# A change to a kernel

A Trainium2 kernel in Tile. Each change is traced through the code before it is run; then its result is given, and at the end why.

## The inputs

From the reference program:

~~~python
D_MODEL = 1024
BATCH = 1
SEQ = 1024
DEPTH = 1
D_CONV = D_MODEL
CONV_A_WIDTH = 3
GDN_HEADS = D_MODEL // 128
HEAD_K = 128
HEAD_V = 128
KEY_DIM = GDN_HEADS * HEAD_K
VAL_DIM = GDN_HEADS * HEAD_V
CONV_QKV_WIDTH = 5
N_DIR = 2
CHUNK = 64
NORM_EPS = 1e-6
L2_EPS = 1e-6
SPLITS = (D_CONV, D_CONV, D_CONV, D_CONV,
          KEY_DIM, KEY_DIM, VAL_DIM, VAL_DIM,
          N_DIR * GDN_HEADS, N_DIR * GDN_HEADS,
          D_MODEL, D_MODEL)
N_IN = sum(SPLITS)
kernel_name = "hybrid_conv_gdn_bidir_adaln"
_drawn_inputs = setup_inputs
def setup_inputs(seed: int = 0) -> dict:
    key = jax.random.key(seed)
    ks = jax.random.split(key, 16)
    f32 = jnp.float32
    x = jax.random.normal(ks[0], (BATCH, SEQ, D_MODEL), f32)
    c = jax.random.normal(ks[1], (BATCH, D_MODEL), f32)
    w_ada = jax.random.normal(ks[2], (DEPTH, D_MODEL, 3 * D_MODEL), f32) * D_MODEL ** -0.5
    b_ada = jax.random.normal(ks[3], (DEPTH, 3 * D_MODEL), f32) * 0.02
    norm_w = 1.0 + 0.01 * jax.random.normal(ks[4], (DEPTH, D_MODEL), f32)
    w_in = jax.random.normal(ks[5], (DEPTH, D_MODEL, N_IN), f32) * D_MODEL ** -0.5
    conv_a_w = jax.random.normal(ks[6], (DEPTH, CONV_A_WIDTH, D_CONV), f32) * CONV_A_WIDTH ** -0.5
    conv_qkv_w = jax.random.normal(ks[7], (DEPTH, CONV_QKV_WIDTH, 2 * KEY_DIM + VAL_DIM), f32) * CONV_QKV_WIDTH ** -0.5
    a_log = jnp.log(jax.random.uniform(ks[8], (DEPTH, N_DIR, GDN_HEADS), f32, 1.0, 16.0))
    dt = jnp.exp(jax.random.uniform(ks[9], (DEPTH, N_DIR, GDN_HEADS), f32,
                                    float(np.log(1e-3)), float(np.log(1e-1))))
    dt_bias = dt + jnp.log(-jnp.expm1(-dt))
    gdn_norm_w = 1.0 + 0.01 * jax.random.normal(ks[10], (DEPTH, HEAD_V), f32)
    w_pa = jax.random.normal(ks[11], (DEPTH, D_CONV, D_MODEL), f32) * D_CONV ** -0.5
    w_pb = jax.random.normal(ks[12], (DEPTH, VAL_DIM, D_MODEL), f32) * VAL_DIM ** -0.5
    w_o = jax.random.normal(ks[13], (DEPTH, D_MODEL, D_MODEL), f32) * D_MODEL ** -0.5
    final_norm_w = 1.0 + 0.01 * jax.random.normal(ks[14], (D_MODEL,), f32)
    return {"x": x, "c": c, "w_ada": w_ada, "b_ada": b_ada, "norm_w": norm_w, "w_in": w_in,
            "conv_a_w": conv_a_w, "conv_qkv_w": conv_qkv_w, "a_log": a_log, "dt_bias": dt_bias,
            "gdn_norm_w": gdn_norm_w, "w_pa": w_pa, "w_pb": w_pb, "w_o": w_o,
            "final_norm_w": final_norm_w}
def setup_inputs(seed=0):
    import zlib
    import numpy as np
    out = dict(_drawn_inputs(seed))
    spreads = {}
    factors = {'norm_w': 5.217, 'gdn_norm_w': 64.0, 'final_norm_w': 33.173, 'a_log': 8.0, 'dt_bias': 8.0}
    for name, (base, spread) in spreads.items():
        noise = np.random.default_rng([zlib.crc32(name.encode()), seed]).standard_normal(out[name].shape)
        drawn = base * np.exp(spread * noise) if base else spread * noise
        out[name] = __import__('jax').numpy.asarray(drawn.astype(out[name].dtype))
    for name, factor in factors.items():
        out[name] = (out[name] * factor).astype(out[name].dtype)
    return out
~~~

## The kernel

This version passes the check below. Parts that the changes do not touch are left out, as marked.

~~~python
from contextlib import ExitStack, contextmanager
import concourse.bass as bass
import concourse.tile as tile
from concourse import mybir
from concourse._compat import with_exitstack
from concourse.masks import make_identity
F32 = mybir.dt.float32
F32R = mybir.dt.float32r
AF = mybir.ActivationFunctionType
ALU = mybir.AluOpType
PSUM = bass.MemoryType.PSUM
DRAM = bass.MemoryType.DRAM
P = 128
T = 1024
KT = 8
H = 8
NC = 8
EPS = 1e-6
NEG = -1.0e4
A_BG, A_CG, A_X, A_Z, Q0, K0, V0, Z0, G_A, G_B = (8 * i for i in range(10))
RESERVE = 8
PELOG = []
class Op:
    def __init__(self, engine, issue, cost, extra, table, prio, seq):
        self.engine, self.issue, self.cost, self.extra, self.table = engine, issue, cost, extra, table
        self.key, self.ready, self.left, self.after = (prio, seq), 0.0, 0, []
class Slot:
    def __init__(self):
        self.read = self.write = self.fill = 0.0
        self.reads, self.writes, self.fills = [], [], []
class Scheduler:
    HOP = 0.1
    def __init__(self, pe):
        self.pe, self.t, self.prio, self.seq = pe, 0.0, 2, 0
        self.where, self.count, self.slots = {}, {}, {}
        self.free, self.queue, self.table, self.waiting = {}, {}, None, 0
        self.done, self.held = set(), set()
    @contextmanager
    def priority(self, n):
        before, self.prio = self.prio, n
        yield
        self.prio = before
    def next_slot(self, pool, tag, bufs):
        return id(pool), tag, self.count.get((id(pool), tag), 0) % bufs
    def place(self, ap, pool, tag, bufs):
        self.where[ap.tensor.name] = self.next_slot(pool, tag, bufs)
        self.count[id(pool), tag] = self.count.get((id(pool), tag), 0) + 1
        return ap
    def parts(self, ap):
        name = ap.tensor.name
        slot = self.where.get(name, name)
# ... lines 52 to 54 left out
        return [self.slots.setdefault((slot, i), Slot()) for i in range(p, p + (ap.shape[0] + 31) // 32)]
# ... lines 56 to 58 left out
    def record(self, engine, issue, outs, ins, cost, extra, table, fill):
        op = Op(engine, issue, cost, extra, table, self.prio, self.seq)
        self.seq += 1
        op.reads = [s for ap in ins for s in self.parts(ap)]
        op.writes = [s for ap in outs for s in self.parts(ap)]
        op.fill = fill
        deps = set()
        for s in op.reads:
            op.ready = max(op.ready, s.write, s.fill)
            deps.update(s.writes, s.fills)
        for s in op.writes:
            op.ready = max(op.ready, s.read, s.fill)
            deps.update(s.reads, s.fills)
            if fill:
                op.ready = max(op.ready, s.write)
                deps.update(s.writes)
        op.left = len(deps)
        for d in deps:
            d.after.append(op)
        for s in op.reads:
            s.reads.append(op)
        for s in op.writes:
            (s.fills if fill else s.writes).append(op)
        self.waiting += 1
        if not op.left:
            self.queue.setdefault(engine, []).append(op)
    def issue(self, op, at):
        load = 1.28 if op.table and op.table != self.table else 0.0
        self.table = op.table or self.table
        op.issue()
        self.free[op.engine] = at + op.cost + load
        end = at + op.cost + load + op.extra + self.HOP
# ... lines 91 to 93 left out
        for s in op.writes:
            if op.fill:
                s.fills.remove(op)
                s.fill = max(s.fill, end)
# ... lines 98 to 100 left out
        for d in op.after:
            d.left -= 1
            d.ready = max(d.ready, end)
            if not d.left:
                self.queue.setdefault(d.engine, []).append(d)
        self.waiting -= 1
    def can(self, outs, ins):
        r = 0.0
        for ap in ins:
            for s in self.parts(ap):
                if s.writes or s.fills:
                    return None
                r = max(r, s.write, s.fill)
        for ap in outs:
            for s in self.parts(ap):
                if s.reads or s.fills:
                    return None
                r = max(r, s.read, s.fill)
        return r
    def ready(self, what, *a):
        if what == "need":
            return 0.0 if a[0] in self.done else None
        if what == "tile":
            return 0.0 if self.clear(self.next_slot(a[0], a[2], a[4])) else None
        if what == "bank":
            slot = self.next_slot(a[0], "b", 2)
            if slot in self.held or not self.clear(slot):
                return None
            r = self.can([], a[2])
            return None if r is None else max([r] + [self.slots[slot, i].read for i in range(4) if (slot, i) in self.slots])
        if what in ("matmul", "transpose"):
            return self.can([a[0]], a[1])
        return 0.0
    def step(self, stream):
        what, a, back = stream[1][0], stream[1][1:], None
        if what == "bank":
            slot = self.next_slot(a[0], "b", 2)
            self.held.add(slot)
            back = self.place(a[0].tile([P, 512], F32, tag="b", name=a[1]), a[0], "b", 2)
        elif what == "tile":
            pool, shape, tag, name, bufs, dtype = a
            back = self.place(pool.tile(shape, dtype, tag=tag, name=name, bufs=bufs), pool, tag, bufs)
        elif what == "free":
            self.held.discard(self.where[a[0].tensor.name])
        elif what == "mark":
            self.done.add(a[0]); print("MARK %.1f"%self.t, a[0])
        elif what in ("matmul", "transpose"):
            out, ins, kw = a
# ... lines 149 to 156 stand in the diff
                for s in self.parts(ap):
                    s.read = max(s.read, self.t)
        try:
            stream[1] = stream[0].send(back)
            return True
        except StopIteration:
            return False
    def run(self, streams):
        live = [[g, next(g)] for g in streams]
        while live or self.waiting:
            again = True
            while again:
                again = False
                for s in list(live):
                    while s[1][0] in ("need", "tile", "free", "mark") and self.ready(*s[1]) is not None:
                        again = True
                        if not self.step(s):
                            live.remove(s)
                            break
            best = pick = engine = None
            for e, ops in self.queue.items():
                if ops:
                    at = max(self.free.get(e, 0.0), min(op.ready for op in ops))
                    if best is None or at < best:
                        best, engine = at, e
            first = None
            for s in live:
                r = self.ready(*s[1])
                if r is not None and (first is None or r < first):
                    first, pick = r, s
                    if r <= self.t:
                        break
            if pick is not None and (engine is None or max(self.t, first) < best):
                if first > self.t + 0.5:
                    print("JUMP %.1f -> %.1f"%(self.t, first), [(z[0].__name__, z[0].gi_frame.f_locals.get('h'), z[1][0], (z[1][1] if z[1][0]=='need' else getattr(z[1][1],'name','')), self.ready(*z[1])) for z in live if z[1][0]!='need' or z[0].__name__=='fill'])
                self.t = max(self.t, first)
                if not self.step(pick):
                    live.remove(pick)
            else:
                if engine is None:
                    print("DEAD", self.t, self.waiting)
                    for z in live: print(z[0].__name__, z[0].gi_frame.f_locals.get('h'), [getattr(q,'name',q) for q in z[1]][:6])
                assert engine is not None, "streams wait for each other"
                op = min((op for op in self.queue[engine] if op.ready <= best), key=lambda op: op.key)
                self.queue[engine].remove(op)
                self.issue(op, best)
class Engine:
    def __init__(self, sched, name, engine):
        self._sched, self._name, self._engine = sched, name, engine
    def cost(self, op, outs, ins):
        n = outs[0].free_size() / 1000.0
        if self._name == "dma":
            return max(0.46, min(outs[0].nbytes(), ins[0].nbytes()) / 360e3), 2.2
        if self._name == "act":
            return 0.07 + 0.83 * n + 0.09 * (len(ins) > 1) + 0.09 * (len(outs) > 1), 0.0
        if self._name == "pool":
            return (0.1 + 2.2 * n if "tensor" in op else 0.04 + 0.7 * n), 0.0
        fast = op in ("tensor_copy", "tensor_scalar", "memset") and ins and ins[0].space != PSUM
        return 0.07 + 0.06 * (op == "scalar_tensor_tensor") + (0.52 if fast else 1.04) * n, 0.0
    def __getattr__(self, op):
        real = getattr(self._engine, op)
        def call(*args, **kw):
            aps = [x for x in args if isinstance(x, bass.AP)]
            outs = aps[:1] + [kw[k] for k in ("out", "accum_out") if k in kw]
            ins = aps[1:] + [v for k, v in kw.items() if k not in ("out", "accum_out") and isinstance(v, bass.AP)]
            outs = [o for o in outs if o is not None]
            table = next((x for x in args if x in (AF.Silu, AF.Exp, AF.Sigmoid)), None) if self._name == "act" else None
            cost, extra = self.cost(op, outs, ins)
            self._sched.record(self._name, lambda: real(*args, **kw), outs, ins, cost, extra, table, op == "memset")
        return call
@with_exitstack
def block(ctx: ExitStack, tc: tile.TileContext, x, cT, wada, badaT, nwT, win, wab, cva, cvq,
          alog, dtb, gnw, wpa, wpb, wo, fnw, out, dbg=None):
    nc = tc.nc
    sched = Scheduler(nc.tensor)
    V, S, G, Q = (Engine(sched, n, e) for n, e in (("dve", nc.vector), ("act", nc.scalar), ("pool", nc.gpsimd),
# ... lines 233 to 236 left out
    wp = pool("wp", 2)
    dr = pool("dr", 1, space=DRAM)
    pp = pool("pp", 2, space=PSUM)
    pg = pool("pg", 2, space=PSUM)
    pc = pool("pc", 2, space=PSUM)
    po = pool("po", 2, space=PSUM)
# ... lines 243 to 248 left out
    cvq_t = cp.tile([P, 24, 5], F32, name="cvq_t")
    cva_t = cp.tile([P, 8, 3], F32, name="cva_t")
    gnw_t = cp.tile([P, 1], F32, name="gnw_t")
    sc_t = cp.tile([P, KT], F32, name="sc_t")
    badaT_t = cp.tile([P, 24], F32, name="badaT_t")
# ... lines 254 to 259 left out
    def mm(out, lhsT, rhs, **kw):
        return "matmul", out, (lhsT, rhs), kw
    def tr(out, in_):
        return "transpose", out, (in_, ident), {}
    def get(pl, name, *deps):
        return "bank", pl, name, deps
    def free(ps):
        return "free", ps
    def tile_of(pl, shape, tag, name, bufs, dtype=F32):
        return "tile", pl, shape, tag, name, bufs, dtype
    def urgent():
        return sched.priority(0)
    def kmul(ps, w, k, half):
        wh, wl = (t[:, ch(k)] for t in w)
        sl = ch(half, 512)
# ... lines 275 to 281 stand in the diff
        for q in range(2):
            raw = yield tile_of(wp, [P, 512], "wraw", f"wr_{name}_{q}", 2)
            with sched.priority(1):
                Q.dma_start(raw, src[:, ch(q, 512)])
                S.activation(hi[:, ch(q, 512)], raw, AF.Copy)
                G.tensor_tensor(lo[:, ch(q, 512)], raw, hi[:, ch(q, 512)].bitcast(F32), ALU.subtract)
        weights[name] = hi, lo
        yield "mark", ("w", name)
    def loader(i=0, n=None):
        while n is None or i < n:
            yield "need", ("want", i)
            if wanted[i] is None:
                return
            yield from load_weights(wp, *wanted[i])
            i += 1
    def want(src, name):
        wanted.append(None if src is None else (src, name))
        return "mark", ("want", len(wanted) - 1)
    ctx.enter_context(tc.manual_schedule(engines={nc.tensor.engine}))
    hctx = ctx.enter_context(ExitStack())
    hp = hctx.enter_context(tc.tile_pool(name="hp", bufs=1))
    hhi = [hp.tile([P, T], F32R, name=f"hhi{k}") for k in range(KT)]
    hlo = [hp.tile([P, T], F32R, name=f"hlo{k}") for k in range(KT)]
    gctx = ctx.enter_context(ExitStack())
    gctx.enter_context(tc.manual_schedule(engines={e.engine for e in (nc.vector, nc.scalar, nc.gpsimd, nc.sync)}))
# ... lines 307 to 311 left out
    G.affine_select(out=maskF, in_=maskF, pattern=[[1, P]], compare_op=ALU.is_ge, fill=NEG,
                    base=0, channel_multiplier=-1)
    G.affine_select(out=maskB, in_=maskB, pattern=[[-1, P]], compare_op=ALU.is_ge, fill=NEG,
# ... lines 315 to 320 left out
    rows = gc_.tile([P, 512], F32R, name="rows")
    selc = gc_.tile([P, 64], F32R, name="selc")
    gcm = gc_.tile([P, 16, NC], F32, name="gcm")
    beta = gc_.tile([P, 16, NC], F32, name="beta")
    exps = gc_.tile([P, 3, 16, NC], F32, name="exps")
    negeg = gc_.tile([P, 16, NC], F32, name="negeg")
    eg, esuf, gl = exps[:, 0], exps[:, 1], exps[:, 2]
    with tc.tile_pool(name="st", bufs=1) as st:
        cT_t = st.tile([P, KT], F32, name="cT_t")
# ... lines 330 to 339 stand in the diff
        triB = st.tile([P, P], F32, name="triB")
        G.affine_select(out=triF, in_=ones, pattern=[[1, P]], compare_op=ALU.is_ge, fill=0.0,
                        base=0, channel_multiplier=-1)
        G.affine_select(out=triB, in_=ones, pattern=[[-1, P]], compare_op=ALU.is_ge, fill=0.0,
                        base=0, channel_multiplier=1)
        lowh = st.tile([P, P], F32, name="lowh")
        G.affine_select(out=lowh, in_=ones, pattern=[[0, P]], compare_op=ALU.is_ge, fill=0.0,
                        base=63, channel_multiplier=-1)
        triFc = st.tile([P, P], F32, name="triFc")
        triBc = st.tile([P, P], F32, name="triBc")
        sufF = st.tile([P, P], F32, name="sufF")
        sufB = st.tile([P, P], F32, name="sufB")
        V.tensor_tensor(triFc, triF, lowh, ALU.subtract)
        V.tensor_tensor(sufF, ones, triF, ALU.subtract)
        V.tensor_tensor(sufB, ones, triB, ALU.subtract)
        V.tensor_tensor(triBc, lowh, sufB, ALU.subtract)
        for half in range(2):
            b = 64 * half
            V.tensor_tensor(selc[:, 32 * half : 32 * half + 32], ident[:, b : b + 32],
# ... lines 359 to 370 stand in the diff
        mod = st.tile([P, 16], F32, name="mod")
        wabr = st.tile([P, KT, 32], F32, name="wabr")
        Q.dma_start(wabr, wab)
        wab1 = st.tile([P, KT, P], F32R, name="wab1")
        wab2 = st.tile([P, KT, P], F32R, name="wab2")
        G.memset(wab1.bitcast(F32), 0.0)
        G.memset(wab2.bitcast(F32), 0.0)
        S.activation(wab1[:, :, 0:32], wabr, AF.Copy)
        S.activation(wab2[:, :, 0:32], wabr, AF.Copy)
        V.tensor_tensor(wab1[:, :, 32:64], wabr, wab1[:, :, 0:32].bitcast(F32), ALU.subtract)
# ... lines 381 to 402 stand in the diff
                    if nb % 3 == 2:
                        S.activation(dst, srcp, AF.Copy)
                    else:
# ... lines 406 to 422 stand in the diff
                    V.scalar_tensor_tensor(acc, ws[0][:, d, :], sc_t[:, d : d + 1], acc, ALU.mult, ALU.add)
                t = ws[1]
                for d in range(KT):
# ... lines 426 to 457 stand in the diff
                for half in range(2):
                    banks.append((yield get(pl, f"{name}_{half}")))
            for k in range(KT):
                yield "need", ("h", k)
                for half in range(2):
# ... lines 463 to 472 stand in the diff
            for i in range(2):
                for half in range(2):
# ... lines 475 to 498 stand in the diff
            V.tensor_scalar(beta, beta, 1.0, None, ALU.add)
            V.reciprocal(beta, beta)
            V.scalar_tensor_tensor(ax, xs, -1.0, xs, ALU.mult, ALU.min)
            S.activation(e_, ax, AF.Exp)
            V.tensor_scalar(z_, e_, 2.0, None, ALU.add)
            V.reciprocal(z_, z_)
            V.tensor_tensor(z_, z_, e_, ALU.mult)
            V.tensor_tensor(z2, z_, z_, ALU.mult)
            V.tensor_scalar(pl, z2, 1.0 / 15, None, ALU.mult)
            for o in (13, 11, 9, 7, 5, 3):
                V.scalar_tensor_tensor(pl, pl, 1.0 / o, z2, ALU.add, ALU.mult)
            V.scalar_tensor_tensor(pl, pl, 1.0, z_, ALU.add, ALU.mult)
            V.tensor_scalar(xs, xs, 0.0, None, ALU.max)
            V.scalar_tensor_tensor(xs, pl, 2.0, xs, ALU.mult, ALU.add)
            yield free(abp)
            V.tensor_tensor(g, xs, ea[:, :, None].to_broadcast([P, 16, NC]), ALU.mult)
            tab = yield get(pg, "tab", g)
            gf, gb = (g[:, 8 * d : 8 * d + 8, :].rearrange("p a c -> p (a c)") for d in range(2))
            for i, (mf, mb) in enumerate(((triFc, triBc), (triF, triB), (sufF, sufB), (ones, ones))):
                yield mm(tab[:, 128 * i : 128 * i + 64], mf, gf)
                yield mm(tab[:, 128 * i + 64 : 128 * i + 128], mb, gb)
            V.tensor_copy(gcm.rearrange("p a c -> p (a c)"), tab[:, 0:128])
            S.activation(exps.rearrange("p k a c -> p (k a c)"), tab[:, 128:512], AF.Exp)
            V.tensor_scalar(negeg, eg, -1.0, None, ALU.mult)
# ... lines 523 to 529 stand in the diff
                V.tensor_copy(gpads[0][:, :, o : o + 8], g[:, 0:8, :].rearrange("p a c -> p c a"))
                V.tensor_copy(gpads[1][:, :, o + 8 : o + 16], g[:, 8:16, :].rearrange("p a c -> p c a"))
                V.tensor_copy(gpads[2][:, :, o + 16 : o + 32], eg.rearrange("p a c -> p c a"))
            ps = yield get(pg, "rows_ps", *gpads)
            for half in range(2):
                for cc in range(4):
                    c = 4 * half + cc
                    slot = ps[64 * half : 64 * half + 64, P * cc : P * cc + P]
                    yield mm(slot, gpads[0][:, c, :], triFc, start=True, stop=False)
                    yield mm(slot, gpads[1][:, c, :], triBc, start=False, stop=False)
                    yield mm(slot, gpads[2][:, c, :], ident, start=False, stop=True)
            S.activation(rows, ps, AF.Copy)
# ... lines 542 to 548 stand in the diff
    def big(tag, name, bufs=1):
        return tile_of(gp, [P, T], tag, name, bufs)
    def product_of(name, half):
        ps = yield get(pp, f"pp_{name}_{half}", weights[name][0])
        for k in range(KT):
            yield from kmul(ps, weights[name], k, half)
        return ps
    def conv5(xp, ct, dst):
        V.tensor_scalar(dst, xp[:, 0:T], cvq_t[:, ct, 0:1], None, ALU.mult)
        for j in range(1, 5):
            V.scalar_tensor_tensor(dst, xp[:, j : j + T], cvq_t[:, ct, j : j + 1], dst, ALU.mult, ALU.add)
        S.activation(dst, dst, AF.Silu)
    npad = [0]
    tiles = {}
    def conv(h, name, ct0, tag, bufs, ready=None):
        xp = xpads[npad[0] % 2]
        npad[0] += 1
        for half in range(2):
            if ready is None or ready:
                ps = ready[half] if ready else (yield from product_of(f"{name}{h}", half))
                with urgent():
                    S.activation(xp[:, 2 + 512 * half : 514 + 512 * half], ps, AF.Copy)
                yield free(ps)
        dst = yield big(tag, f"{name}T{h}", bufs)
        conv5(xp, ct0 + h, dst)
        tiles[name, h] = dst
        yield "mark", (name, h)
    def sigmoid(name, j, dst_d):
        xp = xpads[npad[0] % 2]
        npad[0] += 1
        for half in range(2):
            ps = yield from product_of(f"{name}{j}", half)
            with urgent():
                S.activation(xp[:, 2 + 512 * half : 514 + 512 * half], ps, AF.Sigmoid)
            yield free(ps)
        Q.dma_start(dst_d[j], xp[:, 2 : T + 2])
    def silu_z(h):
        sz = yield big("tmp", f"sz{h}", 2)
        for half in range(2):
            ps = yield from product_of(f"z{h}", half)
            with urgent():
                S.activation(sz[:, ch(half, 512)], ps, AF.Silu)
            yield free(ps)
        tiles["z", h] = sz
        yield "mark", ("z", h)
    def sel(i, half):
        return selc[:, i + 32 * half : i + 32 * half + 1].to_broadcast([P, P])
    ghead = {}
    def prep_k(h):
        yield ("need", ("k", h))
        if h >= 2:
            yield ("need", ("chain_e", h - 2))
        kT = tiles["k", h]
        ktok = yield big("ktok", f"ktok{h}", 2)
        kss = yield tile_of(gp, [P, 5, NC], "kss", f"kss{h}", 2)
        cols = yield tile_of(gp, [P, 3, 2, NC], "cols", f"cols{h}", 2)
        junk = yield tile_of(gp, [P, P], "sqj", f"sqj{h}", 1)
        D = []
        for d in range(2):
            D.append((yield big(f"D{d}", f"D{d}_{h}", 2)))
        N = []
# ... lines 610 to 612 left out
        for half in range(2):
# ... lines 614 to 639 left out
        for half in range(2):
# ... lines 641 to 675 left out
    def prep_q(h):
# ... lines 677 to 679 left out
        kT, D, junk = gh["kT"], gh["D"], gh["junk"]
        qT = tiles["q", h]
        qss = yield tile_of(gp, [P, 3, NC], "qss", f"qss{h}", 2)
        qg = [(yield big("qg0", f"qg0_{h}", 2)), qT]
        for half in range(2):
# ... lines 685 to 691 left out
        for half in range(2):
# ... lines 693 to 712 left out
        for half in range(2):
# ... lines 714 to 721 left out
    def chain(h):
# ... lines 723 to 726 left out
        kT, ktok, A, N, N3, Vb, bk, wk = (gh[n] for n in ("kT", "ktok", "A", "N", "N3", "Vb", "bk", "wk"))
# ... lines 728 to 804 left out
        def omul(c, lt, rt):
            first = sum(seen[4 * (c // 4) : 4 * (c // 4) + 4]) == 0
# ... lines 807 to 809 left out
        for n in range(NC):
# ... lines 811 to 823 left out
            for d, c in enumerate(cs):
                yield mm(cb[d][:, 128:256], U[d][:, ch(c)], rr[d])
                if n < NC - 1:
                    with urgent():
                        vw[d] = yield tile_of(gp, [P, P], f"vw{d}", f"vw{h}_{d}_{n}", 1)
                        S.activation(vw[d], cb[d][:, 128:256], AF.Copy, scale=wk[:, d, c : c + 1])
            with urgent():
                for d, c in enumerate(cs):
                    vn[d] = yield tile_of(gp, [P, P], f"vn{d}", f"vn{h}_{d}_{n}", 1)
                    S.activation(vn[d], cb[d][:, 128:256], AF.Copy, scale=bk[:, d, c : c + 1])
            if n < NC - 1:
                for d, c in enumerate(cs):
                    yield mm(cb[d][:, 256:384], ktok[:, ch(c)], vw[d])
                    with urgent():
                        sn = yield tile_of(gp, [P, P], f"S{d}", f"S{h}_{d}_{n}", 2)
                        if n:
                            V.scalar_tensor_tensor(sn, St[d], gl[:, 8 * d + h, c : c + 1], cb[d][:, 256:384],
                                                   ALU.mult, ALU.add)
# ... lines 842 to 846 left out
        for d in range(2):
            yield free(cb[d])
        oss = yield tile_of(gp, [P, 3, NC], "oss", f"oss{h}", 2)
        os_ = vp
        for half in range(2):
            S.activation(os_[:, ch(half, 512)], ob[half], AF.Copy)
            yield free(ob[half])
        for c in range(NC):
            S.activation(junk, os_[:, ch(c)], AF.Square, accum_out=oss[:, 0, c : c + 1])
        V.scalar_tensor_tensor(oss[:, 1], oss[:, 0], 1.0 / 128, qss[:, 1], ALU.mult, ALU.mult)
        V.tensor_scalar(oss[:, 1], oss[:, 1], EPS, None, ALU.add)
# ... lines 858 to 860 left out
        for c in range(NC):
            V.tensor_scalar(os_[:, ch(c)], os_[:, ch(c)], oss[:, 2, c : c + 1], None, ALU.mult)
        yield ("mark", ("chain_e", h))
        yield ("mark", ("chain", h))
    def head_out(h):
        yield ("need", ("chain", h))
        yield ("need", ("z", h))
        sz, os_ = tiles["z", h], ghead[h]["vp"]
        for half in range(2):
            ps = yield get(po, f"otp{h}_{half}", os_)
            for cc in range(4):
                yield tr(ps[:, ch(cc)], os_[:, ch(4 * half + cc)])
            V.scalar_tensor_tensor(sz[:, ch(half, 512)], ps, gnw_t[:, 0:1], sz[:, ch(half, 512)], ALU.mult, ALU.mult)
            yield free(ps)
        Q.dma_start(yb_d[h], sz)
        yield ("mark", ("out", h))
    def fill():
        jobs = []
# ... lines 879 to 886 stand in the diff
        gates = [(G_A + j, f"ga{j}", sigmoid("ga", j, sga_d), []) for j in range(8)]
        gates += [(G_B + j, f"gb{j}", sigmoid("gb", j, sgb_d), []) for j in range(8)]
        def choose():
            if jobs and (not gates or len(gates) <= RESERVE or all(n in sched.done for n in jobs[0][3])):
                return jobs.pop(0)
# ... lines 892 to 899 stand in the diff
            for n in job[3]:
                yield "need", n
            yield "need", ("w", job[1])
# ... lines 903 to 909 stand in the diff
        return pl.tile([P, 512], F32, tag="b", name=name)
    def wtile(src, name):
        with tc.high_priority():
            hi = wp.tile([P, KT * P], F32R, tag="whi", name=f"wh_{name}")
            lo = wp.tile([P, KT * P], F32R, tag="wlo", name=f"wl_{name}")
            for q in range(2):
                raw = wp.tile([P, 512], F32, tag="wraw", name=f"wr_{name}_{q}")
                Q.dma_start(raw, src[:, ch(q, 512)])
                S.activation(hi[:, ch(q, 512)], raw, AF.Copy)
                G.tensor_tensor(lo[:, ch(q, 512)], raw, hi[:, ch(q, 512)].bitcast(F32), ALU.subtract)
        return hi, lo
    def product(w, mhi, mlo, half, name):
        ps = bank(pp, f"pp_{name}_{half}")
        for k in range(KT):
# ... lines 924 to 927 left out
            PE.matmul(ps, wl, mhi[k][:, sl], start=False, stop=k == KT - 1)
# ... lines 929 to 931 left out
    yhi = [yp.tile([P, T], F32R, name=f"yhi{k}") for k in range(KT)]
    ylo = [yp.tile([P, T], F32R, name=f"ylo{k}") for k in range(KT)]
    with tc.tile_pool(name="ap", bufs=2, reuse_waits="tile") as ap:
# ... lines 935 to 938 left out
        for j in range(8):
            xp = axp[j % 2]
            bg = ap.tile([P, T], F32, tag="bg", name=f"bg{j}", bufs=1)
            w = wtile(win[A_BG + j], f"bg{j}")
            for half in range(2):
                ps = product(w, hhi, hlo, half, f"bg{j}")
                with tc.high_priority():
                    S.activation(bg[:, ch(half, 512)], ps, AF.Copy)
            w = wtile(win[A_X + j], f"ax{j}")
            for half in range(2):
                ps = product(w, hhi, hlo, half, f"ax{j}")
                V.tensor_tensor(xp[:, 1 + 512 * half : 513 + 512 * half], ps, bg[:, ch(half, 512)], ALU.mult)
            acc = ap.tile([P, T], F32, tag="acc", name=f"acc{j}", bufs=2)
            V.tensor_scalar(acc, xp[:, 0:T], cva_t[:, j, 0:1], None, ALU.mult)
            for i in range(1, 3):
                V.scalar_tensor_tensor(acc, xp[:, i : i + T], cva_t[:, j, i : i + 1], acc, ALU.mult, ALU.add)
            w = wtile(win[A_CG + j], f"cg{j}")
            for half in range(2):
                ps = product(w, hhi, hlo, half, f"cg{j}")
                V.tensor_tensor(acc[:, ch(half, 512)], ps, acc[:, ch(half, 512)], ALU.mult)
            sz = ap.tile([P, T], F32, tag="az", name=f"az{j}", bufs=1)
            w = wtile(win[A_Z + j], f"az{j}")
            for half in range(2):
                ps = product(w, hhi, hlo, half, f"az{j}")
                with tc.high_priority():
                    S.activation(sz[:, ch(half, 512)], ps, AF.Silu)
            V.tensor_tensor(acc, acc, sz, ALU.mult)
            S.activation(yhi[j], acc, AF.Copy)
            V.tensor_tensor(ylo[j], acc, yhi[j].bitcast(F32), ALU.subtract)
# ... lines 968 to 972 left out
    with tc.tile_pool(name="bs", bufs=2, reuse_waits="tile") as bs:
# ... lines 974 to 995 left out
                raw = wp.tile([P, 512], F32, tag="wraw", name=f"wor{n}_{k}")
# ... lines 997 to 1005 left out
    with tc.tile_pool(name="ms", bufs=1, reuse_waits="tile", side="right") as ms:
# ... lines 1007 to 1020 left out
    ep = ctx.enter_context(tc.tile_pool(name="ep", bufs=1, reuse_waits="tile"))
# ... lines 1022 to 1024 left out
    psm = bank(pc, "psg")
    gcol = ep.tile([P, KT], F32, name="gcol")
    for j in range(8):
        wt = ep.tile([P, KT, P], F32, tag="wadag", name=f"wadag{j}", bufs=3)
# ... lines 1029 to 1032 left out
    for half in range(2):
        ps = bank(pg, f"gbc{half}")
# ... lines 1035 to 1061 left out
def layout(inputs):
    import numpy as np
    def f(name):
        return np.asarray(inputs[name])
# ... lines 1066 to 1071 left out
    wada = f("w_ada")[0]
# ... lines 1073 to 1090 left out
def build(nc, arrays, dbg=None, **kw):
    aps = {n: nc.dram_tensor(f"in_{n}", a.shape, mybir.dt.from_np(a.dtype), kind="ExternalInput").ap()
# ... lines 1093 to 1104 left out
~~~

## The check

Each version is built for the chip and then run in the instruction-level simulator with its race detector on. The run must end, and the outputs must be finite and agree with the reference within bounds. A version can fail by a data race, a semaphore race, a deadlock, NaN or inf, wrong values, a read of memory that it has not written, or a refusal by the build. The simulator fills memory that was never written with NaN and refuses most reads of bytes that still belong to an earlier tile. Tile gives a tile its slot at its first write; tiles of one tag take their slots in the order in which the code first writes them, while other ready work may be reordered; a deadlock over slots is found when the kernel is built. The race detector takes semaphore waits and drains, with what follows from them, as order. Queue order serves between TensorE's matmuls and transposes, except in the row-tile case below; on another engine it does not order a compute instruction's write after an earlier compute instruction's read, whatever the distance. It also counts as data races, when nothing orders them, two engines on one PSUM bank and 32-partition quadrant, reads included; two matmuls from different row tiles of one tiling mode into one bank and quadrant; and two Pool instructions in which different Q7 cores both read or both write the same 16 partitions, the cores being counted from each operand's start partition. A wait on an engine's compute instruction covers its earlier compute instructions. Most reads of SBUF or PSUM bytes last written under another tensor's name are refused, padding included.

## Change 1, to the kernel above

~~~diff
--- before.py
+++ after.py
@@ -149,8 +149,7 @@
             getattr(self.pe, what)(out, *ins, **kw)
             n = ins[1].free_size() if what == "matmul" else P
             passes = 2 if what == "transpose" else 4 if ins[1].dtype == F32 else 1
-            PELOG.append(self.t)
-            self.t += n * passes / 2400.0 + 0.003
+            self.t += max(n, ins[0].shape[0]) * passes / 2400.0 + 0.003
             for s in self.parts(out):
                 s.write = max(s.write, self.t + self.HOP)
             for ap in ins:
@@ -275,7 +274,7 @@
         yield mm(ps, wh, hhi[k][:, sl], start=k == 0, stop=False)
         yield mm(ps, wh, hlo[k][:, sl], start=False, stop=False)
         yield mm(ps, wl, hhi[k][:, sl], start=False, stop=k == KT - 1)
-    weights, wanted = {}, []
+    weights, wanted, early = {}, [], {}
     def load_weights(pl, src, name, tag="w"):
         hi = yield tile_of(pl, [P, KT * P], f"{tag}hi", f"wh_{name}", 2, F32R)
         lo = yield tile_of(pl, [P, KT * P], f"{tag}lo", f"wl_{name}", 2, F32R)
@@ -330,10 +329,9 @@
         nw_t = st.tile([P, KT], F32, name="nw_t")
         alog_t = st.tile([P, 16], F32, name="alog_t")
         dtb_t = st.tile([P, 16], F32, name="dtb_t")
-        for t, src in ((cT_t, cT), (badaT_t, badaT), (nw_t, nwT), (cvq_t, cvq), (cva_t, cva), (gnw_t, gnw)):
-            Q.dma_start(t, src)
-        Q.dma_start(alog_t, alog.to_broadcast([P, 16]))
-        Q.dma_start(dtb_t, dtb.to_broadcast([P, 16]))
+        with urgent():
+            Q.dma_start(cT_t, cT)
+            S.activation(sc_t, cT_t, AF.Silu)
         ones = st.tile([P, P], F32, name="ones")
         G.memset(ones, 1.0)
         triF = st.tile([P, P], F32, name="triF")
@@ -359,12 +357,8 @@
                             ident[:, b + 32 : b + 64], ALU.add)
         selab = st.tile([64, 32], F32, name="selab")
         V.tensor_tensor(selab, ident[0:64, 0:32], ident[0:64, 32:64], ALU.add)
-        S.activation(sc_t, cT_t, AF.Silu)
         ea = st.tile([P, 16], F32, name="ea")
-        S.activation(ea, alog_t, AF.Exp)
-        V.tensor_scalar(ea, ea, -1.0, None, ALU.mult)
         bp1 = st.tile([P, KT], F32, name="bp1")
-        V.tensor_scalar(bp1, badaT_t[:, 8:16], 1.0, None, ALU.add)
         ones_c = ones[:, 0:1]
         xnT = st.tile([P, KT, T], F32, name="xnT")
         junk = st.tile([P, T], F32, name="junk")
@@ -381,22 +375,28 @@
         def norm_x():
             xts = []
             def load(t):
-                xt = yield tile_of(st, [P, T], "xt", f"xt{t}", 4)
+                xt = yield tile_of(st, [P, T], "xt", f"xt{t}", 8)
                 xts.append(xt)
-                rs = yield tile_of(st, [P, 4], "rs", f"rs{t}", 4)
+                rs = yield tile_of(st, [P, 4], "rs", f"rs{t}", 8)
                 with urgent():
                     Q.dma_start(xt, x[0, ch(t), :])
                     S.activation(junk, xt, AF.Square, accum_out=rs[:, 0:1])
                     V.tensor_scalar(rs[:, 1:2], rs[:, 0:1], 1.0 / T, EPS, ALU.mult, ALU.add)
                     G.tensor_tensor(rs[:, 2:3], rs[:, 1:2], neg_half[:, 0:1], ALU.pow)
                     V.tensor_scalar(xt, xt, rs[:, 2:3], None, ALU.mult)
-            for t in range(4):
+            for t in range(8):
                 yield from load(t)
+            for t, src in ((badaT_t, badaT), (nw_t, nwT), (cvq_t, cvq), (cva_t, cva), (gnw_t, gnw)):
+                Q.dma_start(t, src)
+            Q.dma_start(alog_t, alog.to_broadcast([P, 16]))
+            Q.dma_start(dtb_t, dtb.to_broadcast([P, 16]))
+            V.tensor_scalar(bp1, badaT_t[:, 8:16], 1.0, None, ALU.add)
+            yield "mark", "x loads"
             nb = 0
             for t in range(8):
                 xt = xts[t]
                 for q in range(2):
-                    ps = yield get((pg, pp, pc, po)[nb % 4], f"xtp{t}_{q}", xt)
+                    ps = yield get((pp, pc, po)[nb % 3], f"xtp{t}_{q}", xt)
                     for k in range(4):
                         yield tr(ps[:, ch(k)], xt[:, ch(4 * q + k)])
                     dst, srcp = xnT[:, 4 * q : 4 * q + 4, ch(t)], ps.rearrange("p (k t) -> p k t", k=4)
@@ -406,17 +406,20 @@
                         V.tensor_copy(dst, srcp)
                     yield free(ps)
                     nb += 1
-                if t + 4 < 8:
-                    yield from load(t + 4)
+                yield "mark", ("x", t)
             yield "mark", "x"
         def modulate():
-            accs = []
+            yield "need", "x loads"
+            loaded = {}
+            psm = yield get(pg, "psm")
             def load(k):
                 ws = []
                 for j, col in ((0, 8 + k), (1, k)):
-                    wt = yield tile_of(st, [P, KT, P], "wada", f"wada{k}_{j}", 4)
+                    if k < 4:
+                        yield "need", ("x", 2 * k + j)
+                    wt = yield tile_of(st, [P, T], "xt", f"wada{k}_{j}", 8)
                     Q.dma_start(wt, wada[col])
-                    ws.append(wt)
+                    ws.append(wt.rearrange("p (d c) -> p d c", d=KT))
                 acc = yield tile_of(st, [P, P], "acc", f"acc{k}", 3)
                 V.tensor_scalar(acc, ws[0][:, 0, :], sc_t[:, 0:1], None, ALU.mult)
                 for d in range(1, KT):
@@ -426,32 +429,36 @@
                     S.activation(t[:, d, :], t[:, d, :], AF.Copy, scale=sc_t[:, d : d + 1])
                 for n in (4, 2, 1):
                     G.tensor_tensor(t[:, 0:n], t[:, 0:n], t[:, n : 2 * n], ALU.add)
-                accs.append((acc, t[:, 0]))
+                loaded[k] = acc, t[:, 0]
             for k in range(2):
                 yield from load(k)
-            yield "need", "x"
-            psm = yield get(pg, "psm")
             for k in range(KT):
                 if k + 2 < KT:
                     yield from load(k + 2)
                 for j in range(2):
-                    yield mm(psm[:, 2 * k + j : 2 * k + j + 1], accs[k][j], ones[:, 0:1])
-                V.scalar_tensor_tensor(mod[:, 2 * k : 2 * k + 1], psm[:, 2 * k : 2 * k + 1], bp1[:, k : k + 1],
-                                       nw_t[:, k : k + 1], ALU.add, ALU.mult)
-                V.tensor_tensor(mod[:, 2 * k + 1 : 2 * k + 2], psm[:, 2 * k + 1 : 2 * k + 2],
-                                badaT_t[:, k : k + 1], ALU.add)
-                xk = xnT[:, k, :]
-                V.tensor_scalar(xk, xk, mod[:, 2 * k : 2 * k + 1], mod[:, 2 * k + 1 : 2 * k + 2], ALU.mult, ALU.add)
-                S.activation(hhi[k], xk, AF.Copy)
-                V.tensor_tensor(hlo[k], xk, hhi[k].bitcast(F32), ALU.subtract)
+                    col = psm[:, 2 * k + j : 2 * k + j + 1]
+                    yield mm(col, loaded[k][j], ones[:, 0:1])
+                with urgent():
+                    V.scalar_tensor_tensor(mod[:, 2 * k : 2 * k + 1], psm[:, 2 * k : 2 * k + 1], bp1[:, k : k + 1],
+                                           nw_t[:, k : k + 1], ALU.add, ALU.mult)
+                    V.tensor_tensor(mod[:, 2 * k + 1 : 2 * k + 2], psm[:, 2 * k + 1 : 2 * k + 2],
+                                    badaT_t[:, k : k + 1], ALU.add)
+                yield "mark", ("mod", k)
+            yield free(psm)
+        def hidden():
+            yield "need", "x"
+            for k in range(KT):
+                yield "need", ("mod", k)
+                with urgent():
+                    xk = xnT[:, k, :]
+                    V.tensor_scalar(xk, xk, mod[:, 2 * k : 2 * k + 1], mod[:, 2 * k + 1 : 2 * k + 2], ALU.mult, ALU.add)
+                    S.activation(hhi[k], xk, AF.Copy)
+                    V.tensor_tensor(hlo[k], xk, hhi[k].bitcast(F32), ALU.subtract)
                 yield "mark", ("h", k)
-            yield free(psm)
         abTs = []
         def first_products():
             for n, name in ((K0, "k0"), (Q0, "q0")):
                 yield from load_weights(st, win[n], name, "f")
-            yield want(win[V0], "v0")
-            yield want(win[K0 + 1], "k1")
             yield "need", "x"
             banks = []
             for pl, name in ((po, "ab"), (pc, "k0"), (pp, "q0")):
@@ -463,10 +470,14 @@
                     sl = ch(half, 512)
                     yield mm(banks[half], wab1[:, k, :], hhi[k][:, sl], start=k == 0, stop=False)
                     yield mm(banks[half], wab2[:, k, :], hlo[k][:, sl], start=False, stop=k == KT - 1)
+                if k == 4:
+                    yield want(win[V0], "v0")
+                if k == 6:
+                    yield want(win[K0 + 1], "k1")
                 for i, name in ((2, "k0"), (4, "q0")):
                     for half in range(2):
                         yield from kmul(banks[i + half], weights[name], k, half)
-            abT = yield tile_of(st, [P, T], "xt", "abT", 4)
+            abT = yield tile_of(st, [P, T], "xt", "abT", 8)
             abTs.append(abT[0:64])
             for half in range(2):
                 V.tensor_copy(abT[0:64, ch(half, 512)], banks[half][0:64, :])
@@ -475,24 +486,28 @@
                     S.activation(xpads[i][:, 2 + 512 * half : 514 + 512 * half], banks[2 + 2 * i + half], AF.Copy)
             for ps in banks:
                 yield free(ps)
+            yield want(win[Q0 + 1], "q1")
             yield "mark", "ab"
-        v0 = []
-        def next_product():
+        def next_products():
             yield "need", "ab"
-            yield "need", ("w", "v0")
-            for half in range(2):
-                ps = yield get(pp, f"v0_{half}")
-                v0.append(ps)
-                for k in range(KT):
-                    yield from kmul(ps, weights["v0"], k, half)
+            for name, pl in (("v0", pc), ("k1", po)):
+                yield "need", ("w", name)
+                early[name] = []
+                for half in range(2):
+                    ps = yield get(pl, f"{name}_{half}")
+                    early[name].append(ps)
+                    for k in range(KT):
+                        yield from kmul(ps, weights[name], k, half)
         def decays():
             yield "need", "ab"
+            S.activation(ea, alog_t, AF.Exp)
+            V.tensor_scalar(ea, ea, -1.0, None, ALU.mult)
             abT = abTs[0]
             abp = yield get(pg, "abp", abT)
             for c in range(NC):
                 yield mm(abp[:, 32 * c : 32 * c + 32], abT[:, P * c : P * c + P], selab)
             abv = abp[:, 0:256].rearrange("p (c d) -> p d c", c=NC)
-            sp = (yield tile_of(st, [P, T], "xt", "sp", 4)).rearrange("p (i a c) -> p i a c", i=8, c=NC)
+            sp = (yield tile_of(st, [P, T], "xt", "sp", 8)).rearrange("p (i a c) -> p i a c", i=8, c=NC)
             xs, ax, e_, z_, z2, pl, g = (sp[:, i] for i in range(7))
             V.tensor_tensor(xs, abv[:, 0:16, :], dtb_t[:, :, None].to_broadcast([P, 16, NC]), ALU.add)
             S.activation(beta, abv[:, 16:32, :], AF.Exp, scale=-1.0)
@@ -523,7 +538,7 @@
             yield free(tab)
             gpads = []
             for i in range(3):
-                gpad = yield tile_of(st, [P, T], "xt", f"gpad{i}", 4)
+                gpad = yield tile_of(st, [P, T], "xt", f"gpad{i}", 8)
                 gpads.append(gpad[:, 0:512].rearrange("p (c k) -> p c k", c=NC))
                 G.memset(gpads[i], 0.0)
             for o in (0, 32):
@@ -542,7 +557,7 @@
             for b in (32, 96):
                 V.tensor_tensor(rows[b : b + 32], ps[b : b + 32, :], rows[b : b + 32].bitcast(F32), ALU.subtract)
             yield free(ps)
-        sched.run([norm_x(), modulate(), first_products(), decays(), next_product(), loader(0, 2)])
+        sched.run([modulate(), hidden(), norm_x(), first_products(), decays(), next_products(), loader(0, 3)])
     gp = gctx.enter_context(tc.tile_pool(name="gp", bufs=1, reuse_waits="tile"))
     E2 = gp.tile([P, 32, 32], F32, name="E2")
     et2 = gp.tile([P, 256], F32, name="et2")
@@ -879,8 +894,9 @@
         for h in range(H):
             if h > 1:
                 jobs.append((K0 + h, f"k{h}", conv(h, "k", 8, "kT", 3), [("chain_e", h - 3)] if h >= 3 else []))
+            if h > 1:
+                jobs.append((Q0 + h, f"q{h}", conv(h, "q", 0, "qT", 3), [("chain_e", h - 3)] if h >= 3 else []))
             if h:
-                jobs.append((Q0 + h, f"q{h}", conv(h, "q", 0, "qT", 3), [("chain_e", h - 3)] if h >= 3 else []))
                 jobs.append((V0 + h, f"v{h}", conv(h, "v", 16, "tmp", 2), [("pq", h - 1)]))
                 jobs.append((Z0 + h - 1, f"z{h - 1}", silu_z(h - 1), [("out", h - 2)] if h > 1 else []))
         jobs.append((Z0 + H - 1, f"z{H - 1}", silu_z(H - 1), [("out", H - 2)]))
@@ -892,8 +908,9 @@
             return gates.pop(0) if gates else None
         yield from conv(0, "k", 8, "kT", 3, [])
         yield from conv(0, "q", 0, "qT", 3, [])
-        yield from conv(0, "v", 16, "tmp", 2, v0)
-        job = K0 + 1, "k1", conv(1, "k", 8, "kT", 3), []
+        yield from conv(0, "v", 16, "tmp", 2, early["v0"])
+        yield from conv(1, "k", 8, "kT", 3, early["k1"])
+        job = Q0 + 1, "q1", conv(1, "q", 0, "qT", 3), []
         while job:
             after = choose()
             yield want(*((win[after[0]], after[1]) if after else (None, None)))
@@ -903,7 +920,7 @@
             yield from job[2]
             job = after
     sched.run([chain(h) for h in range(H)] + [head_out(h) for h in range(H)]
-              + [f(h) for h in range(H) for f in (prep_k, prep_q)] + [fill(), loader(2)])
+              + [f(h) for h in range(H) for f in (prep_k, prep_q)] + [fill(), loader(3)])
     gctx.close()
     V, S, G, Q, PE = nc.vector, nc.scalar, nc.gpsimd, nc.sync, nc.tensor
     def bank(pl, name):
~~~

### Trace

1. Hunks in order.
   - `step`: `PELOG` append dropped, matmul cost model widened.
   - `early` dict added.
   - Setup: `cT_t` is loaded and `sc_t` computed up front; six constants, `alog_t`, `dtb_t`, `ea`, `bp1` move.
   - `norm_x`: tag `xt` goes to 8 slots, `rs` to 8; banks rotate over `pp, pc, po`; marks `"x loads"` and `("x", t)`.
   - `modulate`: weights move from tag `wada` (4) to `xt` (8); `psm` is taken early in `pg`; the hidden-state part moves to `hidden`.
   - `first_products`: `want` v0 at k=4, k1 at k=6, and a new `want` q1 at the end.
   - `next_products`: v0 in `pc`, k1 in `po`.
   - `decays`: `ea` here, slots 8.
   - Run lists: `loader(0, 3)`, then `loader(3)`.
   - `fill`: k1 taken from `early`, q1 the first real job.

2. Constants. Are they written before they are read? `norm_x` records the DMAs, then `bp1`, then `"x loads"`. `modulate` opens with `yield "need", "x loads"`, so `bp1`, `nw_t`, `badaT_t` are recorded first. `alog_t` is read after `"ab"`, which follows `"x"`. `cvq_t` is read in the second run. `sc_t` is recorded before all of its readers. All closed.

3. Tag `xt`. Space: before 4 x 4 KiB `xt` plus 4 x 4 KiB `wada`, now 8 x 4 KiB; only `rs` grows, by little. Slots: xt0..7 take 0..7. wada0_0 takes slot 0 after `("x", 0)`, wada0_1 slot 1 after `("x", 1)`, wada3_1 slot 7 after `("x", 7)`. By each mark the transposes of that tile have been emitted. wada4_0 takes slot 0 again, from `load(4)` at k=2, after the k=0 matmuls; wada7_1 takes slot 7 at k=5, after the k=3 matmuls. `abT` is request 24, slot 0; `sp` 1; gpads 2, 3, 4. No live tile is displaced here.

4. `Q.dma_start(wt, wada[col])` now has a [P, 1024] destination where it had [P, 8, 128]. Byte counts agree at 512 KiB. The shape of `wada` is in left-out lines of `layout`, so whether a builder shape check objects is not decided by the printed code.

5. Banks. `psm` holds one `pg` slot until `yield free(psm)`; `abp` takes the other, `tab` the first, `rows_ps` the second. `norm_x` uses no `pg` bank. Its 16 banks split 6/5/5 and each is freed. `first_products` then holds both slots of `po`, `pc` and `pp`, and frees all six. v0 takes `pc`, k1 takes `po`; `conv(0, "v", ...)` and `conv(1, "k", ...)` free them in the second run without needing another bank. xpads: k0 uses 0, q0 1, v0 0, k1 1; these agree with the fills in `first_products`. Each `psm` matmul starts afresh and its two columns are read as data; `first_mm` clears bits, not data, as the Trainium skill's PSUM page states.

6. Weight slots. `load_weights` asks `tile_of(pl, ..., f"{tag}hi", ..., 2, F32R)`: two slots in `wp`. Requests: v0 slot 0, k1 slot 1, q1 slot 0. Question: have v0's matmuls been emitted when q1 takes slot 0? `first_products` ends with `yield want(win[Q0 + 1], "q1")` and then `yield "mark", "ab"`. `next_products` begins with `yield "need", "ab"`. Hence not one of v0's 48 matmuls exists when q1 becomes wanted.

7. Does the tile request hold q1 back? `ready("tile")` asks `self.clear(self.next_slot(...))`. The body of `clear` is left out; what `Slot` holds is `reads`, `writes`, `fills` lists of recorded operations, and `held` is filled only by `"bank"`. A matmul not yet yielded appears nowhere. Was v0's load still pending? It was wanted at k=4; each k has 4 + 12 matmuls of 0.216 us, about 3.5 us, so four trips give 14 us against roughly 3 us of DMA per half and about 2 us of copies. The lists are empty. k1, wanted at k=6, has 7 us and has mostly left `wraw` too. So `place` maps q1 to (`whi`, 0) at once, in the inner `while again` loop, before any matmul of `next_products` is stepped.

8. What follows in the scheduler. q1's `S.activation(hi...)` and the `lo` subtraction are recorded on slot 0. v0's first matmul calls `can([out], ins)`; v0's name maps to the same slot, and `if s.writes or s.fills: return None` blocks it until q1's writes are issued. Emission is therefore: q1's write of `whi` slot 0 on ScalarE, then v0's matmuls on TensorE.

9. Does Tile give wrong data or a wait? v0 and q1 are two tiles of a two-slot tag. q1 gets the slot at its first write, and v0's release depends on all its accessors, the 48 later matmuls included. So the ScalarE copy of q1 must wait for v0's last matmul. Data stay intact if that can be met.

10. Can it be met? ScalarE and TensorE are under `tc.manual_schedule`, so each keeps its emitted order. After `"ab"`, `decays` yields `tab` and `rows_ps` matmuls while v0's 48 run, about 10 us plus the delayed start. `rows_ps` reads `gpads[2]`, copied from `eg`, written by `S.activation(exps..., AF.Exp)`. That Exp comes after the long V chain and the `tab` matmuls, so it sits behind q1's copy, ready about 3 us after the want with priority 1 against 2. On TensorE, the `rows_ps` matmuls are stepped before v0's last ones, since `decays` precedes `next_products` in the list and is chosen once ready.

11. The cycle: q1 copy (ScalarE) waits for v0's last matmul; that stands behind `rows_ps` matmuls on TensorE; those wait for `exps` on ScalarE, which stands behind q1's copy. The earlier `AF.Exp` on `ax` gives a similar loop through `tab`. The `abT` and xpads copies are ready sooner and do not help.

12. Was it so before? Two loads, v0 and k1, were wanted; the third was wanted in `fill` only after `conv(0, "v", ...)`, with v0's matmuls emitted. The change brings a third outstanding load to two slots.

13. The rest. `fill` wants index 3 after k1's matmuls, slot 1, with q1 in slot 0: consistent. Job order in `choose` puts q after k, with the same need on `chain_e`; `qT` has 3 slots. No fault seen there.

14. Weighing: the shape question in step 4 is open and weaker. The three-into-two weight slots follow from printed lines, with the exact interleaving estimated. The forecast is a slot deadlock between ScalarE and TensorE, found when the kernel is built.

Verdict before the run: it deadlocks (chance of passing: 20 in 100).

### Result

The version deadlocked.

~~~text
DeadlockException: Deadlock detected!
Tile wr_ga0_0_981 (needed by I-999, InstDMACopy from kernel.py::224) is waiting for a slot of tag 'wraw' of pool 'wp' (bufs=2); all of that tag's slots are held by wr_q1_0_770, wr_q1_1_771.
Tile wh_q1_768 (needed by I-779, InstActivation from kernel.py::224) is waiting for a slot of tag 'whi' of pool 'wp' (bufs=2); all of that tag's slots are held by wh_k1_729, wh_v0_663.
If the tiles on a line above must be live at the same time, raise bufs= for their tag or give some of them another tag.
  line 1119, in kernel: build(nc, arrays, schedule_with_timeline_sim=True)
  line 1112, in build: with tile.TileContext(nc, **kw) as tc:
~~~

## Trying a fix

Steps 6 and 7 found it: wh_q1 wants a `whi` slot while wh_v0 and wh_k1 hold both; wr_ga0_0 behind wr_q1_0 and wr_q1_1 is the knock-on. A repair must want q1 after v0's 48 matmuls are emitted; a third slot would cost unaccounted SBUF.

~~~diff
--- before.py
+++ after.py
@@ -487,5 +487,4 @@
             for ps in banks:
                 yield free(ps)
-            yield want(win[Q0 + 1], "q1")
             yield "mark", "ab"
         def next_products():
@@ -499,4 +498,6 @@
                     for k in range(KT):
                         yield from kmul(ps, weights[name], k, half)
+                if name == "v0":
+                    yield want(win[Q0 + 1], "q1")
         def decays():
             yield "need", "ab"
~~~

Every v0 matmul now precedes q1's slot-0 writes in emission, so q1 waits only on earlier work. The want order stays v0, k1, q1, and ga0 later takes slot 1 after k1's matmuls. No space or bank is added. `loader(0, 3)` still ends in the first run, because `next_products` always reaches the want. What remains is a fault in the new setup that the deadlock hid, such as the flat `wada` DMA. Chance of passing: 85 in 100.

The patched version passed the check.

The run confirms that wanting q1 after v0's products frees the slot in time, and that the `wada` DMA and the rest of the new setup pass the check with it; the patched version was not run on a chip. The patch cures the fault by mending the emission order. It gives up only the early want of q1, which now stands between v0's products and k1's. The message also names a larger `bufs` for the tag, which was not tried.

## Why change 1 failed

Tile's release rule decides the case: a slot is freed only after every access of its old tile, and the kernel's `Scheduler` sees only recorded operations, so it cannot count matmuls not yet yielded. Before the change, `loader(0, 2)` kept the first run's loader to two loads, and `fill` wanted a third only after `conv(0, "v", ...)`, when v0's products had been emitted.

On a chip. The build stops while the instructions are being ordered, so no program exists and nothing reaches a chip.

The trace in hindsight. The forecast was right. Steps 6, 7 and 9 decided it: q1 was wanted before any of v0's 48 matmuls was emitted. Step 8 holds where step 7 does: the inner `while again` loop serves q1's tile requests before any matmul is stepped, so once q1's copies are recorded there, `can` keeps v0's matmuls back until they are issued. Steps 10 and 11 rest on estimated times; the message does not name their link. Step 7 rested on the left-out body of `clear`; its 7 us for k1 is nearer 6, since 28 matmuls of 0.216 us follow that want, and its 14 us for v0 is nearer 13, since 60 follow that one. Step 1 miscounts: five of the six constants move, as `cT_t` stays up front. In steps 9 and 11 the copy into `whi` waits for the last of the 32 matmuls that read `wh_v0`, not for all 48; the other 16 read `wl_v0`. The patched version keeps the `wada` DMA and passes, so step 4's doubt closes.

To carry over. When a load request is moved earlier, count the tiles of its tag whose readers are not yet emitted; if they fill `bufs`, the new tile's first write can stand ahead of the reads that must free its slot.
